# A change to a kernel

A Trainium2 kernel in raw Bass. Each change is traced through the code before it is run; then its result is given, and at the end why.

## The inputs

From the reference program:

~~~python
D_MODEL = 1024
BATCH = 1
SEQ = 256
DEPTH = 2
MLA_HEADS = 8
MLA_Q_LORA = 512
MLA_KV_LORA = 256
MLA_NOPE = 128
MLA_ROPE = 64
MLA_V = 128
ROPE_THETA = 10000.0
DIFF_HEADS = 8
DIFF_HEAD_DIM = 64
D_FF_DENSE = 2816
N_EXPERTS = 8
TOP_K = 2
D_FF_EXPERT = 3584
Q_BLOCK = 128
EPS = 1e-6
N_DENSE = (DEPTH + 1) // 2
N_MOE = DEPTH // 2
W_CQ = MLA_Q_LORA
W_CKV = MLA_KV_LORA
W_KR = MLA_ROPE
W_DQ = DIFF_HEADS * 2 * DIFF_HEAD_DIM
W_DK = DIFF_HEADS * 2 * DIFF_HEAD_DIM
W_DV = DIFF_HEADS * 2 * DIFF_HEAD_DIM
D_IN = W_CQ + W_CKV + W_KR + W_DQ + W_DK + W_DV
MLA_OUT = MLA_HEADS * MLA_V
DIFF_OUT = DIFF_HEADS * 2 * DIFF_HEAD_DIM
kernel_name = "hybrid_mla_diffattn_gated_moe_encoder"
~~~

The reference program's inputs, by name, type and shape:

~~~text
x: float32 [1, 256, 1024]
positions: int32 [1, 256]
attn_norm_g: float32 [2, 1024]
w_in: float32 [2, 1024, 3904]
w_gate: float32 [2, 1024, 2048]
mla_q_norm_g: float32 [2, 512]
mla_kv_norm_g: float32 [2, 256]
mla_w_uq: float32 [2, 512, 1536]
mla_w_ukv: float32 [2, 256, 2048]
mla_qn_nope_g: float32 [2, 128]
mla_qn_rope_g: float32 [2, 64]
mla_kn_nope_g: float32 [2, 128]
mla_kn_rope_g: float32 [2, 64]
diff_qn_g: float32 [2, 64]
diff_kn_g: float32 [2, 64]
diff_lam_q1: float32 [2, 64]
diff_lam_k1: float32 [2, 64]
diff_lam_q2: float32 [2, 64]
diff_lam_k2: float32 [2, 64]
diff_subln_g: float32 [2, 128]
w_branch_a: float32 [2, 1024, 1024]
w_branch_b: float32 [2, 1024, 1024]
w_out: float32 [2, 1024, 1024]
ffn_norm_g: float32 [2, 1024]
dense_w_gate: float32 [1, 1024, 2816]
dense_w_up: float32 [1, 1024, 2816]
dense_w_down: float32 [1, 2816, 1024]
moe_w_router: float32 [1, 1024, 8]
moe_w_gate: float32 [1, 8, 1024, 3584]
moe_w_up: float32 [1, 8, 1024, 3584]
moe_w_down: float32 [1, 8, 3584, 1024]
~~~

## The kernel

This version passes the check below. Parts that the changes do not touch are left out, as marked.

~~~python
from contextlib import ExitStack
import numpy as np
import concourse.bass as bass
from concourse import mybir
F32 = mybir.dt.float32
F32R = mybir.dt.float32r
BF16 = mybir.dt.bfloat16
U32 = mybir.dt.uint32
I32 = mybir.dt.int32
ALU = mybir.AluOpType
ACT = mybir.ActivationFunctionType
AX = mybir.AxisListType
P = 128
T = 256
TT = T // P
D = 1024
DB = D // P
DEPTH = 2
HEADS = 8
QLB, KLB = 4, 2
ROPE = 64
HALF = ROPE // 2
# ... lines 23 to 25 left out
EXPERTS = 8
EXP_CHUNKS = 3584 // 512
CAP = P
MAX_ROUNDS = -(-T // CAP)
TWO_PI_HI, TWO_PI_MID = 6.28125, 0.0019350051879882812
TWO_PI_LO = float(2 * np.pi - 6.28125 - 0.0019350051879882812)
PI_IN = 3.1415925
ROUND = 12582912.0
LAMBDA_INIT = [0.8 - 0.6 * float(np.exp(-0.3 * l)) for l in range(DEPTH)]
def columns(*parts):
    at, n = {}, 0
    for name, width in parts:
# ... lines 38 to 47 stand in the diff
PIECES = dict(cq=(0, 3), kv=(1, 2), dq0=(4, 5), dk0=(6, 7), qr=(8,), v=(9,), qn0=(10,), kn=(11,),
              dv0=(12, 13), qn1=(14,), dq1=(15, 16), dv1=(17, 18), dk1=(19, 20), g0=(21, 22), g1=(23, 24), g2=(25, 26),
              g3=(27, 28), a0=(29, 30), a1=(31, 32), b0=(33, 34), b1=(35, 36), o=(37, 38, 39, 40))
# ... lines 51 to 58 left out
PRE = 2 * ATT_PIECES + len(DENSE)
PIECE = 2048
# ... lines 61 to 70 left out
CHUNKS = ("kv", "cq", "dq0", "dk0", "qr", "qn0", "kn0", "kn1", "qn1", "dq1", "dk1")
# ... lines 72 to 77 left out
BANKS = ("proj0", "proj1", "proj2", "score0", "score1", "trans0", "trans1", "ctx")
def bank_table():
    jobs, used = {}, {b: 0 for b in BANKS}
    def put(l, bank, *names):
        for name in names:
            jobs[l, name] = (bank, used[bank])
            used[bank] += 1
    def turns(l, which):
        put(l, "trans0", which + "0")
        put(l, "score0", which + "1")
        put(l, "trans0", which + "2")
        put(l, "score1", which + "3")
    for l in range(DEPTH):
# ... lines 91 to 96 stand in the diff
        put(l, "score1", "dq0.1", "v0.1", "v1.1", "kn0.1")
        for h in range(HEADS):
            put(l, f"score{h % 2}", f"S{h}")
        for d in range(HEADS):
            put(l, "score0", f"E{d}.0")
            put(l, "score1", f"E{d}.1")
# ... lines 103 to 140 left out
JOBS, MOE_START = bank_table()
# ... lines 142 to 146 left out
def along(k, rnd, per_rnd, e=0, per_e=0):
    v = k
    for reg, per in ((rnd, per_rnd), (e, per_e)):
        v = v + reg * per if isinstance(reg, int) else reg * per + v
    return v
def first_round(rnd):
    return isinstance(rnd, int) and rnd == 0
def gran(k, rnd, e=0):
    return along(k, rnd, GRANS, e, PER_EXPERT)
def step_no(c, rnd, e=0):
    return along(c, rnd, EXPERTS * EXP_CHUNKS, e, EXP_CHUNKS)
def step_use(name, s, rnd, e=0):
# ... lines 159 to 172 stand in the diff
        def place(name, shape, at, dt=F32):
            return nc.alloc_sbuf_tensor_at(name, [P] + shape, dt, offset=at)
        top = [SBUF_AT]
        def keep(name, shape, dt=F32):
            t = place(name, shape, top[0], dt)
            n = 4
            for s in shape:
                n *= s
# ... lines 181 to 187 stand in the diff
        eps = keep("eps", [1])
        mx, nmx, sums, rcp = (keep(n, [12]) for n in ("mx", "nmx", "sums", "rcp"))
        ss, ms, ry, rq = (keep(n, [STAT_COLS]) for n in ("ss", "ms", "ry", "rq"))
        ssx, msx, epsx, rsx, rqx = (keep(n, [2 * DEPTH, TT]) for n in ("ssx", "msx", "epsx", "rsx", "rqx"))
        rt = keep("rt", [6, TT, EXPERTS])
        sc1 = keep("sc1", [8, TT])
        back = keep("back", [5, 2, TT])
        back_at = keep("back_at", [2, TT], U32)
# ... lines 196 to 201 left out
        w_next, w_now = keep("w_next", [1]), keep("w_now", [1])
        idx = keep("idx", [1], U32)
        selb = keep("selb", [TT * EXPERTS], BF16)
        x_tok = keep("x_tok", [TT, D])
# ... lines 206 to 209 left out
        base = top[0]
        K = 1024
# ... lines 212 to 223 left out
        gates = place("gates", [TT, 2 * D], base + 44 * K)
        qrT = place("qrT", [HEADS // 2, T], base + 60 * K)
        v_mla = place("v_mla", [TT, D], base + 64 * K)
        ob = place("ob", [TT, D], base + 64 * K)
        hT_hi, hT_lo = (place(n, [DB, T], base + at * K, F32R) for n, at in (("hT_hi", 72), ("hT_lo", 80)))
        obT_hi, obT_lo = (place(n, [DB, T], base + at * K, F32R) for n, at in (("obT_hi", 72), ("obT_lo", 80)))
        oaT_hi, oaT_lo = (place(n, [DB, T], base + at * K, F32R) for n, at in (("oaT_hi", 88), ("oaT_lo", 96)))
# ... lines 231 to 236 stand in the diff
        rspare = place("rspare", [512], base + 109 * K + 512)
        junk = place("junk", [D], base + 109 * K + 512, BF16)
        lamv = place("lamv", [DEPTH, 4, 64], base + 44 * K)
# ... lines 240 to 243 left out
        ang, revs = (place(n, [TT, HALF], base + at * K) for n, at in (("ang", 52), ("revs", 53)))
# ... lines 245 to 253 left out
        grow = place("grow", [D], base + 32 * K)
        y_sent = place("y_sent", [D], base + 32 * K)
        y_hi = place("y_hi", [D], base + 32 * K, F32R)
        he_hi, he_lo = (place(n, [DB, CAP], base + at * K, F32R) for n, at in (("he_hi", 84), ("he_lo", 88)))
        hidT_hi, hidT_lo = (place(n, [4, CAP], base + at * K, F32R) for n, at in (("hidT_hi", 92), ("hidT_lo", 94)))
        hidT_end = [place(n, [4, CAP], base + at * K, F32R) for n, at in (("hidT_end_hi", 84), ("hidT_end_lo", 86))]
# ... lines 260 to 265 stand in the diff
        y_lo = place("y_lo", [D], base + 108 * K, F32R)
        zeros = place("zeros", [D], base + 108 * K)
        junk_r = place("junk_r", [D], base + 84 * K, BF16)
        ps = {b: ctx.enter_context(nc.psum_tensor(f"ps_{b}", [P, 2 * T], F32)) for b in BANKS}
        full = {b: sem(f"{b}_full") for b in BANKS}
        free = {b: sem(f"{b}_free") for b in BANKS}
# ... lines 272 to 276 left out
        piece_lo = sem("piece_lo")
        hi_used = sem("hi_used")
        piece_used = sem("piece_used")
# ... lines 280 to 286 stand in the diff
        angle_ready = sem("angle_ready")
        sin_ready = sem("sin_ready")
        lam_dot = sem("lam_dot")
# ... lines 290 to 342 left out
        y_hi_ready = sem("y_hi_ready")
# ... lines 344 to 353 left out
        gran_done = sem("gran_done")
# ... lines 355 to 359 left out
        y_ready = sem("y_ready")
# ... lines 361 to 374 left out
        def zbuf_before(l, name):
# ... lines 376 to 378 left out
            before = CHUNKS[i % len(CHUNKS)]
            return JOBS[i // len(CHUNKS), "KR" if before == "kv" else before + "b"]
        def table(which, k, t, n, half=slice(0, ROPE)):
            ap = tabs[:, which, k, t, half]
            return ap.unsqueeze(1).broadcast_to((P, n, ap.shape[-1]))
# ... lines 384 to 387 left out
        def x_count(l, which):
            return {(0, 0): 0, (0, 1): 4, (1, 0): 8, (1, 1): 12}[l, which]
# ... lines 390 to 398 stand in the diff
                if g >= RAW:
# ... lines 400 to 407 stand in the diff
            for dst, src in ((lamv[:], lam_vecs), (posr[:], pos_row), (posc[:], pos_col)):
                sp.dma_start(dst, src).then_inc(pos_in, 16)
# ... lines 410 to 412 left out
            sp.wait_ge(piece_used, at + 32)
            sp.dma_start(grow[:], ffn_row).then_inc(row_in, 16)
            sp.dma_start(wr[:], w_router).then_inc(row_in, 16)
            def fill(n, src):
                sp.dma_start(w_raw[n], src).then_inc(gran_full[n], 16)
            freed = [at + 32] * 4 + [at + 36, at + 37, at + 38] + [at + 40] * 4 + [at + 39, at + 40, at + 41]
            for n in range(WS):
                sp.wait_ge(piece_used, freed[n])
                fill(n, w_exp[n])
            sp.wait_ge(htok_ready, TT)
            sp.dma_start(h_rows.rearrange("(t p) d -> p t d", p=P), htok[:]).then_inc(rows_stored, 16)
            def one(arr, i):
                return arr[bass.ds(i, 1)].rearrange("a p n -> p (a n)")
            def refill(i, rnd):
                for n in range(WS):
                    sp.wait_ge(gran_done, along(n + 1 - WS, rnd, GRANS, i, WS))
# ... lines 429 to 431 left out
            sp.wait_ge(rounds_ready, 1)
            n = sp.value_load(nrnd[0:1, 0:1], min_val=1, max_val=MAX_ROUNDS)
            with sp.If(n > 1):
# ... lines 435 to 437 left out
                for half in range(2):
                    for t in range(TT):
                        sp.wait_ge(rows_out[t][half], MAX_ROUNDS)
            for half in range(2):
                for t in range(TT):
                    cols = slice(half * 512, (half + 1) * 512)
                    sp.wait_ge(rows_out[t][half], 1)
                    sp.dma_start(out[t * P:(t + 1) * P, cols], x_tok[:, t, cols]).then_inc(out_sent, 16)
            sp.wait_ge(out_sent, TT * 2 * 16)
        @block.tensor
        def _(pe):
            owed = []
            def release(sem_):
                owed.append(sem_)
# ... lines 452 to 457 left out
            def take(bank, n):
                pe.wait_ge(free[bank], n + 1)
                return ps[bank]
            def open_(l, name):
                return take(*JOBS[l, name])
            def mm(o, lhsT, rhs, k, n):
                m = nc.tensor.matmul(o, lhsT, rhs, start=(k == 0), stop=(k == n - 1))
                if k < n - 1:
                    pay(m)
                return m
            def three(o, x_h, x_l, w_h, w_l, first, last):
                m = nc.tensor.matmul(o, x_h, w_h, start=first, stop=False)
                pay(m)
                m2 = nc.tensor.matmul(o, x_l, w_h, start=False, stop=False)
                return m2, nc.tensor.matmul(o, x_h, w_l, start=False, stop=last)
            def product(l, job, g, t, x, k0, nk, w, c0=0, pitch=None, first=False, last=False, ends=False):
                bank, n = JOBS[l, job]
                o = take(bank, n) if first else ps[bank]
                x_h, x_l = x
# ... lines 477 to 483 left out
                if last:
                    m.then_inc(full[bank], 1)
# ... lines 486 to 491 left out
            def turn(l, job, srcs):
# ... lines 493 to 495 left out
                    m = nc.tensor.transpose(o[:, b * P:(b + 1) * P], src, c_("ident"))
                    if b < len(srcs) - 1:
                        pay(m)
                m.then_inc(full[bank], 1)
            def warm(l, job, n):
                bank, k = JOBS[l, job]
                o = take(bank, k)
                for i in range(n):
                    m = nc.tensor.transpose(o[:, 0:P], c_("ident"), c_("ident"))
# ... lines 505 to 510 stand in the diff
                if l == 0 and name == "x":
                    pe.wait_ge(x_in[min(j, 2)], 16)
# ... lines 513 to 516 left out
                turn(l, f"{name}{j}", blocks_of(x_tok, (2 * j, 2 * j + 1)))
# ... lines 518 to 527 left out
            def attention(l):
# ... lines 529 to 535 left out
                def first_piece():
                    for part, ready in enumerate((first_lo, piece_lo)):
                        pe.wait_ge(ready, 1)
                        pe.wait_ge(h_ready, 2 * part + 2)
                        for t in range(TT):
                            product(l, f"cq.{t}", at, t, h, 2 * part, 2, 512, 2 * part * 512, first=part == 0,
                                    ends=part == 1 and t == TT - 1)
# ... lines 543 to 559 left out
                def pair_scores(u):
# ... lines 561 to 567 left out
                    for q in range(TT):
                        for v, o, r in pair:
                            m = mm(o[:, q * T:(q + 1) * T], qrT[r, v // 2, q * P:(q + 1) * P], krT[r, :], TT + q, 4)
                            if q == TT - 1:
                                m.then_inc(full[JOBS[l, f"S{v}"][0]], 1)
                def scores(u):
                    d = u - HEADS
                    pe.wait_ge(operand, nth(OPERANDS, l, f"dk{d // 4}b"))
                    for c in range(2):
                        bank, _ = JOBS[l, f"E{d}.{c}"]
# ... lines 578 to 581 left out
                        m.then_inc(full[bank], 1)
# ... lines 583 to 590 left out
                def weigh(u):
                    pe.wait_ge(probT_ready, l * 2 * HEADS + u + 1)
                    o = open_(l, f"C{u}")
                    if u < HEADS:
                        pe.wait_ge(value, nth(VALUES, l, f"v{u // 4}.1"))
                        for k in range(TT):
                            m = mm(o[:, 0:T], blk(v_mla[:, k], u), probT[:, u % 2, k], k, TT)
                    else:
                        d = u - HEADS
                        pe.wait_ge(value, nth(VALUES, l, f"dv{d // 4}.1"))
                        for q in range(TT):
                            for k in range(TT):
                                m = mm(o[:, q * P:(q + 1) * P], probT[:, u % 2, k, q * P:(q + 1) * P],
                                       blk(v_diff[:, k], d), k, TT)
# ... lines 605 to 611 stand in the diff
                    proj("cq", 0, 0)
                    turn_x(l, "x", 2)
                    turn_x(l, "x", 3)
# ... lines 615 to 708 left out
                def out_(part, c, t):
# ... lines 710 to 712 left out
                    product(l, f"o{c}.{t}", g, t, mgT, 4 * part, 4, 512, first=part == 0, last=part == 1,
                            ends=t == TT - 1)
# ... lines 715 to 729 left out
            def dense(l):
                def in_(m, c, part, t):
# ... lines 732 to 734 left out
                    if c < FF_CHUNKS - 1:
                        product(l, f"ff{m}{c}.{t}", g, t, h, 4 * part, 4, 512, first=part == 0, last=part == 1,
                                ends=t == TT - 1)
# ... lines 738 to 787 left out
            def route(l):
# ... lines 789 to 801 left out
                m.then_inc(full["trans1"], 1)
# ... lines 803 to 806 left out
                E = EXPERTS
# ... lines 808 to 810 left out
                mm(o[:, 2 * E:4 * E], ranks[:, 1], selb[:, 0:2 * E], 0, 1).then_inc(full["proj2"], 1)
            def gather(bank_value):
                pe.wait_ge(rows_gained, 1)
                pe.wait_ge(gather_ready, 1)
                for half, bank in enumerate(("ctx", "trans1")):
# ... lines 816 to 820 left out
                    m.then_inc(full[bank], 1)
            def turn_rows(number, bank_value):
                pe.wait_ge(herow_in, number)
                for half, bank in enumerate(("ctx", "trans1")):
# ... lines 825 to 827 left out
                        m = nc.tensor.transpose(o[:, b * CAP:(b + 1) * CAP], herow[:, c:c + P], c_("ident"))
                    m.then_inc(full[bank], 1)
            def slot_columns(ready, value):
                pe.wait_ge(weights_ready, ready)
                o = take("proj2", value)
                for t in range(TT):
                    m = mm(o[:, 0:2], G[:, t], pair[:, t], t, TT)
                m.then_inc(full["proj2"], 1)
            def scatter_matrix(value):
                o = take("proj2", value)
                for t in range(TT):
                    m = nc.tensor.transpose(o[:, t * P:(t + 1) * P], G[:, t], c_("ident"))
# ... lines 840 to 847 stand in the diff
                    m = nc.tensor.matmul(o, a_hi, w_h, start=first, stop=False)
                    if owed:
                        m.then_inc(owed.pop(0), 1)
                    nc.tensor.matmul(o, a_lo, w_h, start=False, stop=False)
                    return nc.tensor.matmul(o, a_hi, w_l, start=False, stop=last)
                def granule(k, e):
                    pe.wait_ge(gran_lo, gran(k + 1, rnd, e))
                    return w_hi[k % HS][:], w_low[k % WS]
                def project(m_, s, e):
                    o = take(f"proj{m_}", step_use(f"proj{m_}", s, rnd, e))
                    for half in range(2):
                        if m_ == 0 and s % EXP_CHUNKS == 0:
                            pe.wait_ge(he_ready, along(2 * (s // EXP_CHUNKS) + half + 1, rnd, 2 * EXPERTS, e, 2))
                        h, lo_ = granule(first_gran(s) + 2 * m_ + half, e)
# ... lines 862 to 865 left out
                        if half == 0:
                            m.then_inc(gran_done, 1)
                    m.then_inc(full[f"proj{m_}"], 1)
# ... lines 869 to 871 left out
                def turn(s, e):
                    pe.wait_ge(hid_ready, step_use("hid", s + 1, rnd, e))
                    o = take("trans0", step_use("trans0", s, rnd, e))
                    for f in range(4):
                        m = nc.tensor.transpose(o[:, f * CAP:(f + 1) * CAP], hid_e[:, f * P:(f + 1) * P], c_("ident"))
                        if owed and f < 3:
                            m.then_inc(owed.pop(0), 1)
                    m.then_inc(full["trans0"], 1)
                def down(s, k0, e):
                    c = s % EXP_CHUNKS
                    if c == 0:
                        for b in range(2):
# ... lines 884 to 889 stand in the diff
                            turn(s + 1, e)
                        order = [(k, b) for k in range(2) for b in range(2)]
                        if half and c == EXP_CHUNKS - 1:
                            order = [(k, b) for b in range(2) for k in range(2)]
                        for k, b in order:
                            f = half * 2 + k
                            at_ = slice(k * D + b * 512, k * D + (b + 1) * 512)
                            m = three(ps[f"score{b}"][:], x_h[:, f], x_l[:, f], h[:, at_], lo_[:, at_],
                                      c == 0 and f == 0, c == EXP_CHUNKS - 1 and f == 3)
                            if c == EXP_CHUNKS - 1 and f == 3:
                                m.then_inc(full[f"score{b}"], 1)
                        if half == 0 or c < EXP_CHUNKS - 1:
                            m.then_inc(gran_done, 1)
# ... lines 903 to 930 left out
                for s in range(2, EXP_CHUNKS):
                    step(s, last)
                    if s == 3:
                        scatter_matrix(bank_use("proj2", EXPERTS, rnd))
                down(EXP_CHUNKS - 1, first_gran(EXP_CHUNKS), last)
# ... lines 936 to 944 stand in the diff
                if l % 2 == 0:
                    dense(l)
# ... lines 947 to 956 left out
        def _(act):
            def fresh(bank, n):
                act.wait_ge(full[bank], n + 1)
                return ps[bank]
            def of(l, name):
                return fresh(*JOBS[l, name])
            def gave(l, name):
                act.drain().then_inc(free[JOBS[l, name][0]], 1)
# ... lines 965 to 990 left out
            def row_squares(l, which):
                if (l, which) == (0, 0):
                    for part in range(3):
                        act.wait_ge(x_in[part], 16)
# ... lines 995 to 1002 left out
                roots(rsx[:, n], [(ssx[:, n], rsx[:, n], D, eps[:, 0:1])]).then_inc(xs_ready, 1)
            def sums_of(l, *names):
                parts = []
# ... lines 1006 to 1019 left out
                roots(ry[:, STAT[names[0]][0]:STAT[names[-1]][1]], parts).then_inc(squared, 1)
# ... lines 1021 to 1027 left out
            def roots_of(l, name):
# ... lines 1029 to 1032 left out
                parts = []
# ... lines 1034 to 1037 left out
                roots(ry[:, a:b], parts).then_inc(squared, 1)
# ... lines 1039 to 1313 left out
            def scatter_matrix(value):
                o = fresh("proj2", value)
                A(S[:], o[:, 0:T], ACT.Copy).then_inc(scatter_ready, 1)
                act.drain().then_inc(free["proj2"], 1)
            def experts(rnd):
                def high(k, e):
                    n = k % WS
                    act.wait_ge(gran_full[n], along((k // WS + 1) * 16, rnd, GRANS // WS * 16, e, PER_EXPERT // WS * 16))
                    if k >= HS or not first_round(rnd):
                        act.wait_ge(gran_done, gran(k + 1 - HS, rnd, e))
                    A(w_hi[k % HS][:], w_raw[n], ACT.Copy).then_inc(gran_hi, 1)
                def silu_of_gate(s, e):
                    o = fresh("proj0", step_use("proj0", s, rnd, e))
                    act.wait_ge(hid_ready, step_use("hid", s, rnd, e))
                    A(silu_e[:], o[:], ACT.Silu).then_inc(silu_ready, 1)
                    act.drain().then_inc(free["proj0"], 1)
                def turned(s, e):
                    o = fresh("trans0", step_use("trans0", s, rnd, e))
                    x_h = hidT_end[0] if isinstance(e, int) and e and s == EXP_CHUNKS - 1 else hidT_hi
# ... lines 1333 to 1343 stand in the diff
                    if s:
                        high(down0, e)
                    if s == EXP_CHUNKS + 1:
# ... lines 1347 to 1368 left out
                if first_round(rnd):
                    act.wait_ge(rsx_ready, 2 * DEPTH)
# ... lines 1371 to 1379 left out
                for s in range(2, EXP_CHUNKS):
                    step(s, last, s < EXP_CHUNKS - 1)
                    if s == 3:
                        scatter_matrix(bank_use("proj2", EXPERTS, rnd))
                turned(EXP_CHUNKS - 1, last)
# ... lines 1385 to 1394 stand in the diff
                    dense(l)
                else:
                    act.preload_act_table_set(exp_ln)
                    route(l)
            act.preload_act_table(ACT.Silu)
            act.wait_ge(full["trans1"], MOE_START["trans1"])
            act.wait_ge(full["proj2"], MOE_START["proj2"])
# ... lines 1402 to 1408 left out
        def _(dve):
            V = nc.vector
            def fresh(bank, n):
                dve.wait_ge(full[bank], n + 1)
                return ps[bank]
            def of(l, name):
                return fresh(*JOBS[l, name])
            def gave(l, name):
                dve.drain().then_inc(free[JOBS[l, name][0]], 1)
# ... lines 1418 to 1421 left out
            def lo(g):
# ... lines 1423 to 1426 left out
                V.tensor_tensor(low[g % RAW][:, 0:w], raw[g % RAW][:, 0:w], high[g % HIGH][:, 0:w].bitcast(F32),
                                ALU.subtract).then_inc(piece_lo, 1)
# ... lines 1429 to 1432 left out
            def turned_x(l, name, j):
# ... lines 1434 to 1436 left out
                for b in range(2):
                    k = 2 * j + b
                    V.scalar_tensor_tensor(hT_lo[:, k], o[:, b * T:(b + 1) * T],
                                           g_(l, "ffn" if which else "attn", k), hT_hi[:, k].bitcast(F32),
                                           ALU.mult, ALU.subtract).then_inc(h_ready, 1)
# ... lines 1442 to 1513 left out
            def turned_lat(l, job, at, n):
                o = of(l, job)
                dve.wait_ge(lat_hi_ready, l * (KLB + QLB) + at + n)
                for b in range(n):
                    i = at + b
                    gain = g_(l, "kv_lat", i) if i < KLB else g_(l, "q_lat", i - KLB)
                    V.scalar_tensor_tensor(lat_lo[:, i], o[:, b * T:(b + 1) * T], gain, lat_hi[:, i].bitcast(F32),
                                           ALU.mult, ALU.subtract).then_inc(lat_ready, 1)
# ... lines 1522 to 1528 left out
                V.tensor_copy(pair[:, :, 1], c_("row_no"))
                for t in range(TT):
                    V.tensor_scalar(ang[:, t], c_("inv_freq"), poscf[:, t:t + 1], None, ALU.mult)
# ... lines 1532 to 1566 left out
            def attention(l):
                at = ATT_AT[l]
                def top(u):
# ... lines 1570 to 1578 left out
                    slope = c_("slope")[:, d:d + 1]
                    for c in range(2):
                        o = of(l, f"E{d}.{c}")
                        V.scalar_tensor_tensor(dprob[:, d % 2, c].rearrange("p a b -> p (a b)"),
                                               dist[:].rearrange("p a b -> p (a b)"), slope, o[:], ALU.mult, ALU.add)\
                            .then_inc(free[f"score{c}"], 1)
# ... lines 1585 to 1707 left out
                def low_ob(j):
                    o = of(l, f"ob{j}")
                    dve.wait_ge(ob_hi_ready, l * DB + 2 * j + 2)
                    for b in range(2):
                        k = 2 * j + b
                        V.scalar_tensor_tensor(obT_lo[:, k], o[:, b * T:(b + 1) * T], g_(l, "sub"),
                                               obT_hi[:, k].bitcast(F32), ALU.mult, ALU.subtract).then_inc(ob_ready, 1)
# ... lines 1715 to 1769 left out
            def first_low(k):
                dve.wait_ge(gran_hi, k + 1)
                V.tensor_tensor(w_low[k], w_raw[k], w_hi[k][:].bitcast(F32), ALU.subtract).then_inc(gran_lo, 1)
# ... lines 1773 to 1829 left out
            def route(l):
# ... lines 1831 to 1834 left out
                E = EXPERTS
# ... lines 1836 to 1863 left out
                        V.scalar_tensor_tensor(sc[:, t], src[:, t], sc1[:, m_, t:t + 1], c_("first_wins"),
                                               ALU.is_equal, ALU.mult)
# ... lines 1866 to 1869 left out
                        V.tensor_scalar(onehot[:, t], c_("first_wins"), sc1[:, f_, t:t + 1], None, ALU.is_equal)
# ... lines 1871 to 1873 left out
                dve.drain().then_inc(free["trans1"], 1)
# ... lines 1875 to 1897 left out
            def count_rounds(l):
                E = EXPERTS
# ... lines 1900 to 1913 left out
                    m = V.tensor_scalar(G[:, t], c_("slot_no"), slots_of[:, t, bass.ds(e, 1)], None, ALU.is_equal)
# ... lines 1915 to 1922 left out
                    m = V.tensor_scalar(G[:, t], c_("slot_no"), slots_of[:, t, 0:1], rsx[:, n, t:t + 1], ALU.is_equal,
                                        ALU.mult)
# ... lines 1925 to 1932 left out
            def slot_columns(value):
                o = fresh("proj2", value)
                V.tensor_copy(idx[:], o[:, 1:2]).then_inc(idx_ready, 1)
                V.tensor_copy(w_next[:], o[:, 0:1])
                dve.drain().then_inc(free["proj2"], 1)
            def weights_on():
# ... lines 1939 to 1951 stand in the diff
                    h = he_hi[:, half * 4:half * 4 + 4].rearrange("p a b -> p (a b)")
                    m = V.tensor_tensor(he_lo[:, half * 4:half * 4 + 4].rearrange("p a b -> p (a b)"),
                                        ps[bank][:], h.bitcast(F32), ALU.subtract)
                    m.then_inc(he_ready, 1)
                    dve.drain().then_inc(free[bank], 1)
# ... lines 1957 to 1962 left out
                        V.tensor_tensor(rt[:, 5, t], onehot[:, t], c_("first_wins"), ALU.mult)
# ... lines 1964 to 1983 left out
            def add_back(n, number):
                dve.wait_ge(back_in, number(16 * (n + 1)))
                t = n // 2
                V.tensor_tensor(x_tok[:, t], x_tok[:, t], herow[:], ALU.add).then_inc(back_added, 1)
                dve.drain()
            def experts(rnd):
# ... lines 1990 to 1993 left out
                def turned(s, e):
                    dve.wait_ge(hidT_hi_ready, step_no(s + 1, rnd, e))
                    x_h, x_l = hidT_end if isinstance(e, int) and e and s == EXP_CHUNKS - 1 else (hidT_hi, hidT_lo)
# ... lines 1997 to 1999 left out
                    dve.drain().then_inc(free["trans0"], 1)
                def hidden(s, e):
# ... lines 2002 to 2004 left out
                    dve.drain().then_inc(free["proj1"], 1)
                def step(s, e, more_steps=True):
# ... lines 2007 to 2009 left out
                    if s == EXP_CHUNKS + 1:
                        dve.wait_ge(y_hi_ready, along(2, rnd, 2 * EXPERTS, e, 2))
# ... lines 2012 to 2064 left out
                for s in range(2, EXP_CHUNKS):
                    step(s, last, s < EXP_CHUNKS - 1)
                    if s > 2:
                        add_back(s - 3, lambda n: along(n, rnd, 2 * TT * 16))
# ... lines 2069 to 2076 stand in the diff
                place8 = slots_of[:, :, 0:EXPERTS]
# ... lines 2078 to 2087 stand in the diff
                    dense(l)
                else:
                    route(l)
# ... lines 2091 to 2096 left out
        def _(pool):
            G_ = nc.gpsimd
            def tables(l):
                a, _ = CONST["rope_g"]
# ... lines 2101 to 2126 left out
            for l in range(DEPTH):
# ... lines 2128 to 2134 left out
                pool.wait_ge(full[bank], n + 1)
# ... lines 2136 to 2160 left out
            def gather_rows(rnd, e):
                pool.wait_ge(idx_ready, along(1, rnd, EXPERTS, e, 1))
                pool.wait_ge(he_ready, along(0, rnd, 2 * EXPERTS, e, 2))
                G_.indirect_dma_start(herow[:], None, h_rows, bass.IndirectOffsetOnAxis(ap=idx[:, 0:1], axis=0))\
                    .then_inc(herow_in, 16)
            def store_rows(rnd, e):
                pool.wait_ge(y_hi_ready, along(2 * e + 2, rnd, 2 * EXPERTS))
                pool.dma_start(y_rows[e * CAP:(e + 1) * CAP, :], y_sent[:]).then_inc(y_stored, 16)
            def fetch_back(rnd):
                pool.wait_ge(back_ready, along(1, rnd, 1))
                pool.wait_ge(he_ready, along(2 * EXPERTS, rnd, 2 * EXPERTS))
                pool.wait_ge(y_stored, along(16 + 16 * STORED, rnd, 16 * STORED))
                for n in range(2 * TT):
                    t, k = n // 2, n % 2
                    if n:
                        pool.wait_ge(back_added, along(n, rnd, 2 * TT))
# ... lines 2177 to 2180 left out
            for e in range(1, EXPERTS):
                gather_rows(0, e)
                if e == 1:
                    G_.memset(zeros[0:1, :], 0.0).then_inc(zeros_set, 1)
                    pool.wait_ge(zeros_set, 1)
                    pool.dma_start(y_rows[ZERO_ROW:ZERO_ROW + 1, :], zeros[0:1, :]).then_inc(y_stored, 16)
# ... lines 2187 to 2190 left out
            with pool.If(n > 1):
                with pool.Fori(1, n) as rnd:
                    pool.wait_ge(back_added, along(0, rnd, 2 * TT))
                    for e in range(EXPERTS):
                        gather_rows(rnd, e)
# ... lines 2196 to 2207 stand in the diff
    put("row_no", p[:, None] + P * np.arange(TT))
    put("first_wins", np.arange(EXPERTS, 0, -1)[None])
    freq = np.float32(10000.0) ** (-np.arange(HALF, dtype=np.float32) / np.float32(HALF))
    put("inv_freq", freq[None])
    put("slope", -(2.0 ** -(np.arange(1, HEADS + 1))) * (1 / DIFF_SCALE))
    put("rope_g", np.stack([f["mla_qn_rope_g"], f["mla_kn_rope_g"]], axis=1).reshape(1, -1))
    return c
def layout(a):
    f = {k: np.asarray(v) for k, v in a.items()}
    L = DEPTH
# ... lines 2218 to 2222 left out
        return cols(np.concatenate([v, v], axis=1))
    gains = np.concatenate([cols(f["attn_norm_g"]), cols(f["ffn_norm_g"]), cols(f["mla_q_norm_g"]),
                            cols(f["mla_kv_norm_g"]), cols(f["mla_qn_nope_g"]), cols(f["mla_kn_nope_g"]),
                            twice(f["diff_qn_g"]), twice(f["diff_kn_g"]), cols(f["diff_subln_g"])], axis=2)
    lam = np.stack([f["diff_lam_q1"], f["diff_lam_k1"], f["diff_lam_q2"], f["diff_lam_k2"]], axis=1)
    w_pre = np.zeros((PRE, P, PIECE), np.float32)
    def put(g, w):
        w = w.reshape(P, -1)
        w_pre[g, :, 0:w.shape[1]] = w
# ... lines 2232 to 2260 left out
    w_router = kp(f["moe_w_router"][0]).reshape(P, -1)
    E, C = EXPERTS, EXP_CHUNKS
    g, u = (np.moveaxis(kp(f[n][0]).reshape(E, P, 2, 4, C, 512), (4, 2), (1, 2)).reshape(E * C, 2, P, GRAN)
            for n in ("moe_w_gate", "moe_w_up"))
    d = f["moe_w_down"][0].reshape(E * C, 2, 2, P, D).transpose(0, 1, 3, 2, 4).reshape(E * C, 2, P, GRAN)
    stream = [g[0], u[0]]
    for n in range(1, E * C):
        stream += [g[n], u[n], d[n - 1]]
# ... lines 2269 to 2276 stand in the diff
    from concourse.bass_utils import run_bass_kernel_spmd
    nc = bacc.Bacc("TRN2", target_bir_lowering=False, num_devices=1)
    arrays = {f"in_{k}": np.ascontiguousarray(v) for k, v in layout(inputs).items()}
    args = [nc.dram_tensor(k, v.shape, mybir.dt.from_np(v.dtype), kind="ExternalInput").ap() for k, v in arrays.items()]
    out = nc.dram_tensor("out_rows", (T, D), F32, kind="ExternalOutput").ap()
    h_rows = nc.dram_tensor("h_rows", (T, D), F32).ap()
    y_rows = nc.dram_tensor("y_rows", (ZERO_ROW + 1, D), F32).ap()
# ... lines 2284 to 2286 left out
~~~

## The check

Each version is built for the chip and then run in the instruction-level simulator with its race detector on. The run must end, and the outputs must be finite and agree with the reference within bounds. A version can fail by a data race, a semaphore race, a deadlock, NaN or inf, wrong values, a read of memory that it has not written, or a refusal by the build. The simulator fills memory that was never written with NaN and refuses most reads of bytes that still belong to an earlier tile.

## Change 1, to the kernel above

~~~diff
--- before.py
+++ after.py
@@ -38,10 +38,10 @@
         at[name] = (n, n + width)
         n += width
     return at, n
-CONST, CONST_COLS = columns(("ident", P), ("slope", HEADS), ("inv_freq", HALF), ("rope_g", DEPTH * 2 * ROPE),
-                            ("before", P), ("ones", P), ("slot_no", CAP), ("first_wins", EXPERTS), ("row_no", TT))
 GAIN, GAIN_COLS = columns(("attn", DB), ("ffn", DB), ("q_lat", QLB), ("kv_lat", KLB), ("qn", 1), ("kn", 1),
                           ("dq", 1), ("dk", 1), ("sub", 1))
+CONST, CONST_COLS = columns(("ident", P), ("gains", DEPTH * GAIN_COLS), ("slope", HEADS), ("inv_freq", HALF), ("rope_g", DEPTH * 2 * ROPE),
+                            ("before", P), ("ones", P), ("slot_no", CAP), ("first_wins", EXPERTS), ("row_no", TT))
 STAT, STAT_COLS = columns(("kv", TT), ("kr", TT), ("cq", TT), ("dq0", 16), ("dk0", 16), ("qr", 16), ("qn0", 8),
                           ("kn0", 8), ("kn1", 8), ("qn1", 8), ("dq1", 16), ("dk1", 16), ("ob", 16))
 GROUP = dict(kv=256, kr=64, cq=512, dq0=64, dk0=64, qr=64, qn0=128, kn0=128, kn1=128, qn1=128, dq1=64, dk1=64, ob=128)
@@ -91,6 +91,8 @@
         turns(l, "x")
         put(l, "proj0", "cq.0", "qr.0", "kn1.0")
         put(l, "proj1", "cq.1", "qr.1", "kn1.1")
+        if l == 0:
+            put(l, "proj2", "blank")
         put(l, "proj2", "kv.0", "dk0.0", "qn0.0", "dv0.0")
         put(l, "ctx", "kv.1", "dk0.1", "qn0.1", "dv0.1", *(f"C{u}" for u in range(2 * HEADS)), "b0.1", "o1.0")
         put(l, "score0", "dq0.0", "v0.0", "v1.0", "kn0.0")
@@ -159,14 +161,15 @@
     return step_no(MOE_START.get(name, 0) + s, rnd, e)
 def first_gran(s):
     return 6 * s - 2 if s else 0
-MOE_USES = dict(ctx=(10, 1), trans1=(10, 1), proj2=(9, 1), score0=(8, 1), score1=(8, 1))
+MOE_USES = dict(ctx=(9, 1), trans1=(9, 1), proj2=(10, 1), score0=(9, 1), score1=(8, 1))
+COMBINED = ((("ctx", EXPERTS), ("trans1", EXPERTS)), (("score0", EXPERTS), ("proj2", EXPERTS + 1)))
 STORED = EXPERTS - 1
 ZERO_ROW = STORED * CAP
 def bank_use(bank, k, rnd, e=0):
     per_rnd, per_e = MOE_USES[bank]
     return along(MOE_START[bank] + k, rnd, per_rnd, e, per_e)
 SBUF_AT = 16512
-def build(nc, x_rows, pos_row, pos_col, const, gains, lam_vecs, w_pre, ffn_row, w_router, w_exp, out, h_rows, y_rows):
+def build(nc, x_rows, pos_row, pos_col, const, lam_vecs, w_pre, ffn_row, w_router, w_exp, out, h_rows, y_rows):
     with ExitStack() as ctx:
         def sem(name):
             return ctx.enter_context(nc.semaphore(name))
@@ -181,7 +184,7 @@
             top[0] += -(-n // 32) * 32
             return t
         cst = keep("cst", [CONST_COLS])
-        gn = keep("gn", [DEPTH, GAIN_COLS])
+        gn = place("gn", [DEPTH, GAIN_COLS], SBUF_AT + 4 * CONST["gains"][0])
         lams = keep("lams", [DEPTH, 8])
         poscf = keep("poscf", [TT])
         marks = keep("marks", [8])
@@ -231,6 +234,7 @@
         mgT_hi, mgT_lo = (place(n, [DB, T], base + at * K, F32R) for n, at in (("mgT_hi", 88), ("mgT_lo", 96)))
         lat_hi, lat_lo = (place(n, [KLB + QLB, T], base + at * K, F32R) for n, at in (("lat_hi", 88), ("lat_lo", 96)))
         krT = place("krT", [T], base + 104 * K)
+        blank = place("blank", [P], base + 104 * K)
         dist = place("dist", [TT, T], base + 105 * K)
         tabs = place("tabs", [2, 2, TT, ROPE], base + 107 * K)
         cs = place("cs", [2, TT, HALF], base + 109 * K)
@@ -260,6 +264,7 @@
         silu_e, hid_e = place("silu_e", [4 * P], base + 96 * K), place("hid_e", [4 * P], base + 98 * K)
         G = place("G", [TT, CAP], base + 100 * K)
         S = place("S", [T], base + 102 * K, F32R)
+        S32 = place("S32", [T], base + 102 * K)
         htok = place("htok", [TT, D], base + 104 * K)
         ranks = place("ranks", [2, P], base + 76 * K, BF16)
         herow = place("herow", [D], base + 104 * K)
@@ -280,7 +285,7 @@
         ident_in = sem("ident_in")
         x_in = [sem(f"x_in{n}") for n in range(3)]
         const_in = sem("const_in")
-        gains_in = sem("gains_in")
+        blank_set = sem("blank_set")
         pos_in = sem("pos_in")
         row_in = sem("row_in")
         eps_set = sem("eps_set")
@@ -390,9 +395,10 @@
         block = ctx.enter_context(nc.Block())
         @block.sync
         def _(sp):
-            a, b = CONST["ident"]
+            a, b = CONST["ident"][0], CONST["gains"][1]
             sp.dma_start(cst[:, a:b], const[:, a:b]).then_inc(ident_in, 16)
             rows = x_rows.rearrange("(t p) d -> p t d", p=P)
+            sp.dma_start(x_tok[:, :, 256:512], rows[:, :, 256:512]).then_inc(x_in[1], 16)
             sp.dma_start(raw[0][:, 0:PIECE // 2], w_pre[0, :, 0:PIECE // 2]).then_inc(first_full, 16)
             sp.dma_start(raw[0][:, PIECE // 2:], w_pre[0, :, PIECE // 2:]).then_inc(piece_full[0], 16)
             def load(g):
@@ -400,8 +406,8 @@
                     sp.wait_ge(piece_used, g - RAW + 1)
                 w = width(g)
                 sp.dma_start(raw[g % RAW][:, 0:w], w_pre[g, :, 0:w]).then_inc(piece_full[g % RAW], 16)
+            sp.dma_start(x_tok[:, :, 512:], rows[:, :, 512:]).then_inc(x_in[2], 16)
             load(1)
-            sp.dma_start(x_tok[:, :, 512:], rows[:, :, 512:]).then_inc(x_in[2], 16)
             load(2)
             load(3)
             sp.dma_start(cst[:, b:], const[:, b:]).then_inc(const_in, 16)
@@ -505,6 +511,14 @@
                     if i == n - 2:
                         m.then_inc(full[bank], 1)
                 m.then_inc(free[bank], 1)
+            def multiply_blank(n, ends=False):
+                bank, _ = JOBS[0, "blank"]
+                for i in range(n):
+                    m = nc.tensor.matmul(ps[bank][:, 0:P], blank[:], blank[:], start=True, stop=True)
+                    if ends and i == n - 2:
+                        m.then_inc(full[bank], 1)
+                if ends:
+                    m.then_inc(free[bank], 1)
             def blocks_of(rows, blocks):
                 return [rows[:, t, k * P:(k + 1) * P] for k in blocks for t in range(TT)]
             def turn_x(l, name, j):
@@ -605,7 +619,9 @@
                     m.then_inc(full["ctx"], 1)
                 if l == 0:
                     turn_x(l, "x", 0)
+                    multiply_blank(4)
                     turn_x(l, "x", 1)
+                    multiply_blank(16, True)
                     first_piece()
                 else:
                     pe.wait_ge(h_ready, h_count(l, 0, 4))
@@ -840,8 +856,12 @@
                 m.then_inc(full["proj2"], 1)
             def combine(t, half, bank, value):
                 o = take(bank, value)
-                for n, y in enumerate((y_hi, y_lo)):
-                    m = mm(o[:], S[:, t * P:(t + 1) * P], y[:, half * 512:(half + 1) * 512], n, 2)
+                c = slice(half * 512, (half + 1) * 512)
+                if half == 0:
+                    for n, y in enumerate((y_hi, y_lo)):
+                        m = mm(o[:], S[:, t * P:(t + 1) * P], y[:, c], n, 2)
+                else:
+                    m = mm(o[:], S32[:, t * P:(t + 1) * P], y_sent[:, c], 0, 1)
                 m.then_inc(full[bank], 1)
             def experts(rnd):
                 def three(o, a_hi, a_lo, w_h, w_l, first, last):
@@ -884,6 +904,19 @@
                             take(f"score{b}", bank_use(f"score{b}", s // EXP_CHUNKS, rnd, e))
                     pe.wait_ge(hid_turned, step_no(s + 1, rnd, e))
                     x_h, x_l = hid_parts(s, e)
+                    if isinstance(e, int) and e and c == EXP_CHUNKS - 1:
+                        parts = [granule(k0 + half, e) for half in range(2)]
+                        for b in range(2):
+                            for f in range(4):
+                                h, lo_ = parts[f // 2]
+                                at_ = slice(f % 2 * D + b * 512, f % 2 * D + (b + 1) * 512)
+                                m = three(ps[f"score{b}"][:], x_h[:, f], x_l[:, f], h[:, at_], lo_[:, at_],
+                                          False, f == 3)
+                                if b and f == 1:
+                                    m.then_inc(gran_done, 1)
+                            m.then_inc(full[f"score{b}"], 1)
+                        release(gran_done)
+                        return
                     for half in range(2):
                         h, lo_ = granule(k0 + half, e)
                         if half and isinstance(e, int) and e and s == EXP_CHUNKS - 2:
@@ -936,9 +969,15 @@
                 settle()
                 pe.wait_ge(scatter_ready, along(1, rnd, 1))
                 for half in range(2):
-                    pe.wait_ge(y_ready, along(1 + half, rnd, 2))
-                    for t, bank in enumerate(("ctx", "trans1")):
-                        combine(t, half, bank, bank_use(bank, EXPERTS + half, rnd))
+                    if half == 0:
+                        pe.wait_ge(y_ready, along(1, rnd, 1))
+                    else:
+                        pe.wait_ge(y_hi_ready, along(2 * EXPERTS, rnd, 2 * EXPERTS))
+                    for t, (bank, k) in enumerate(COMBINED[half]):
+                        combine(t, half, bank, bank_use(bank, k, rnd))
+            pe.wait_ge(blank_set, 1)
+            open_(0, "blank")
+            multiply_blank(12)
             pe.wait_ge(ident_in, 16)
             for l in range(DEPTH):
                 attention(l)
@@ -1333,11 +1372,11 @@
                     A(x_h[:].rearrange("p a b -> p (a b)"), o[:], ACT.Copy).then_inc(hidT_hi_ready, 1)
                 def outputs(e):
                     act.wait_ge(y_stored, along(16, rnd, 16 * STORED, e, 16))
-                    y = y_hi if isinstance(e, int) else y_sent
                     for b in range(2):
+                        y = y_hi if isinstance(e, int) and b == 0 else y_sent
                         o = fresh(f"score{b}", bank_use(f"score{b}", 0, rnd, e))
                         A(y[:, b * 512:(b + 1) * 512], o[:], ACT.Identity, scale=w_now[:, 0:1]).then_inc(y_hi_ready, 1)
-                        if not isinstance(e, int):
+                        if not isinstance(e, int) or b:
                             act.drain().then_inc(free[f"score{b}"], 1)
                 def step(s, e, more_steps=True):
                     down0, next0 = first_gran(s) + 4, first_gran(s + 1)
@@ -1385,10 +1424,8 @@
                 outputs(last)
             rows = x_rows.rearrange("(t p) d -> p t d", p=P)
             nc.scalar.dma_start(x_tok[:, :, 0:256], rows[:, :, 0:256]).then_inc(x_in[0], 16)
-            nc.scalar.dma_start(gn[:], gains).then_inc(gains_in, 16)
-            nc.scalar.dma_start(x_tok[:, :, 256:512], rows[:, :, 256:512]).then_inc(x_in[1], 16)
             act.preload_act_table_set(exp_ln)
-            act.wait_ge(gains_in, 16)
+            act.wait_ge(ident_in, 16)
             for l in range(DEPTH):
                 attention(l)
                 if l % 2 == 0:
@@ -1939,13 +1976,11 @@
                 V.tensor_copy(w_now[:], w_next[:])
                 dve.drain()
             def low_outputs(number):
-                for b in range(2):
-                    dve.wait_ge(y_hi_ready, number(b + 1))
-                    half = slice(b * 512, (b + 1) * 512)
-                    m = V.scalar_tensor_tensor(y_lo[:, half], ps[f"score{b}"][:], w_now[:, 0:1],
-                                               y_hi[:, half].bitcast(F32), ALU.mult, ALU.subtract)
-                    m.then_inc(y_ready, 1)
-                    dve.drain().then_inc(free[f"score{b}"], 1)
+                dve.wait_ge(y_hi_ready, number(1))
+                half = slice(0, 512)
+                V.scalar_tensor_tensor(y_lo[:, half], ps["score0"][:], w_now[:, 0:1], y_hi[:, half].bitcast(F32),
+                                       ALU.mult, ALU.subtract).then_inc(y_ready, 1)
+                dve.drain().then_inc(free["score0"], 1)
             def gathered(value, halves=(0, 1)):
                 for half, bank in zip(halves, (("ctx", "trans1")[h] for h in halves)):
                     dve.wait_ge(he_hi_ready, value(half + 1))
@@ -2069,8 +2104,8 @@
                 turned(EXP_CHUNKS - 1, last)
                 low_outputs(lambda n: along(n, rnd, 2 * EXPERTS, last, 2))
                 for half in range(2):
-                    for t, bank in enumerate(("ctx", "trans1")):
-                        o = fresh(bank, bank_use(bank, EXPERTS + half, rnd))
+                    for t, (bank, k) in enumerate(COMBINED[half]):
+                        o = fresh(bank, bank_use(bank, k, rnd))
                         a = x_tok[:, t, half * 512:(half + 1) * 512]
                         V.tensor_tensor(a, a, o[:], ALU.add).then_inc(rows_out[t][half], 1)
                         dve.drain().then_inc(free[bank], 1)
@@ -2078,10 +2113,11 @@
                 dve.drain()
                 V.tensor_scalar(place8, place8, float(-CAP), None, ALU.add)
                 dve.drain()
+            V.memset(blank[:], 0.0).then_inc(blank_set, 1)
             V.memset(eps[:], EPS).then_inc(eps_set, 1)
             for n, s in enumerate(free.values()):
                 V.memset(marks[:, n:n + 1], 0.0).then_inc(s, 1)
-            dve.wait_ge(gains_in, 16)
+            dve.wait_ge(ident_in, 16)
             for l in range(DEPTH):
                 attention(l)
                 if l % 2 == 0:
@@ -2196,12 +2232,13 @@
                         if e:
                             store_rows(rnd, e - 1)
                     fetch_back(rnd)
-def constants(f):
+def constants(f, gains):
     c = np.zeros((P, CONST_COLS), np.float32)
     def put(name, a):
         c[:, CONST[name][0]:CONST[name][1]] = a
     p = np.arange(P)
     put("ident", np.eye(P))
+    put("gains", gains.reshape(P, -1))
     put("ones", 1.0)
     put("before", p[:, None] < p[None, :])
     put("slot_no", np.arange(CAP)[None])
@@ -2269,8 +2306,8 @@
     w_exp = np.concatenate(stream + [d[E * C - 1]], axis=0)
     pos = f["positions"]
     return dict(
-        x_rows=f["x"][0], pos_row=np.repeat(pos, P, axis=0), pos_col=pos.reshape(TT, P).T, const=constants(f),
-        gains=gains, lam_vecs=np.broadcast_to(lam[None], (P, L, 4, 64)), w_pre=w_pre,
+        x_rows=f["x"][0], pos_row=np.repeat(pos, P, axis=0), pos_col=pos.reshape(TT, P).T, const=constants(f, gains),
+        lam_vecs=np.broadcast_to(lam[None], (P, L, 4, 64)), w_pre=w_pre,
         ffn_row=np.broadcast_to(f["ffn_norm_g"][1][None], (P, D)), w_router=w_router, w_exp=w_exp)
 def kernel(**inputs):
     import concourse.bacc as bacc
~~~

### Trace

1. Hunks in order.
- CONST gains a "gains" field after "ident", and GAIN is defined first.
- bank_table: one extra proj2 job, "blank", for l == 0.
- MOE_USES: ctx and trans1 go 10→9, proj2 9→10, score0 8→9. COMBINED is new, and build loses `gains`.
- `gn` becomes an alias inside cst. `blank` is placed at base+104K and S32 at base+102K.
- gains_in is removed and blank_set added.
- SP: the first cst DMA covers ident+gains; x part 1 moves to SP, and x part 2 goes ahead of load(1).
- PE: multiply_blank, with calls around turn_x.
- PE: combine half 1 uses S32 and y_sent, and down has a special branch for the last chunk of the last expert. The waits before combine change, and there are 12 warming products at the start.
- ACT: outputs target and the freeing of score1; two DMAs removed; wait on ident_in.
- DVE: low_outputs handles half 0 only; the combine banks change; memset of blank; wait on ident_in.
- Host: constants(f, gains) and the layout dict.

2. Gains. GAIN_COLS = 8+8+4+2+1+1+1+1+1 = 27, so "gains" is 54 columns at 128..182. cst is the first `keep`, at SBUF_AT, so `SBUF_AT + 4 * CONST["gains"][0]` = 16512+512 is cst[:, 128]. Host side, `put("gains", gains.reshape(P, -1))` writes 54 columns in the [DEPTH, GAIN_COLS] order of gn. Does any gn reader run before the bytes land? The DMA `cst[:, a:b]` with a=0, b=182 raises ident_in by 16. ACT and DVE both do `wait_ge(ident_in, 16)` where they waited for gains_in, and the remainder `cst[:, b:]` keeps const_in. Closed.

3. Space. Old cst: 818 columns = 3272 B, kept as 3296, plus gn 216 B kept as 224, total 3520. New cst: 872 columns = 3488 B, already a multiple of 32. The base moves down by 32 bytes. build's argument order matches the dict without gains. Closed.

4. x loads. x_in[1] and x_in[2] still have one DMA each, and each covers the columns that `pe.wait_ge(x_in[min(j, 2)], 16)` expects: j=1 reads blocks 2 and 3, which are columns 256..511. load(1) waits on piece_used only for g >= RAW. No wait went away with the removed ACT lines except gains_in.

5. Blank job. DVE: `V.memset(blank[:], 0.0).then_inc(blank_set, 1)`. PE: `pe.wait_ge(blank_set, 1)`, then `open_(0, "blank")` is take("proj2", 0), waiting for free >= 1, which the marks memset gives. 12, 4 and 16 products follow, each with start=True into the same 128 columns. In the last call i=14 raises full to 1 and i=15 raises free to 2. kv.0 is now use 1: it waits for free >= 2, and its reader for full >= 2. Counts agree. Nobody reads the products, and TensorE writes land in issue order by the Trainium skill's PSUM page.

6. Do the bytes of blank (512 B at base+104K) clash with krT? krT holds turned key rows, so its writer needs the KR job, which PE runs after the 16th product. Matmuls complete in program order by the TensorE page, so that bank's full covers the reads of blank. dist starts at 105K. The placements on lines 240 to 243 are left out; no printed line puts another early buffer at 104K.

7. Bank counts per MoE round. ctx and trans1: 8 gathers + 1 combine = 9. proj2: 8 slot columns + scatter at k=8 + combine at k=9 = 10. score0: 8 experts + combine at k=8 = 9. score1: 8. These equal MOE_USES. In round 1, score0 expert e is start+9+e, right after round 0's nine. The proj2 start includes blank if MOE_START is built from `used`; JOBS and MOE_START come out of one call.

8. Frees. For the last expert ACT runs `if not isinstance(e, int) or b`: it frees score1 and not score0. DVE's low_outputs frees score0. That is one free each. The combine's score0 take at k=8 needs start+9 frees: start+1 from before, plus 8. proj2 k=9 needs 8 slot frees and ACT's scatter free on top of those from before. DVE frees both after its add. PE and DVE walk COMBINED in the same order: ctx, trans1, score0, proj2. No cycle.

9. Data of half 1. ACT, last expert: b=0 writes y_hi[:, 0:512] (y_hi_ready 15), and b=1 writes y_sent[:, 512:] (16). DVE waits for number(1) = 1+2*7 = 15, reads y_hi half 0, writes y_lo half 0 and raises y_ready once; PE waits for `along(1, rnd, 1)`. For half 1 PE waits for `along(2 * EXPERTS, ...)` = 16, which covers the y_sent write. Both y names share base+32K, and both halves are written before they are read. Before the write ACT waits for y_stored 16+7*16 = 128, which is 7 stores plus the zero row, so no store is still reading.

10. Legality of `mm(o[:], S32[...], y_sent[:, c], 0, 1)`: both operands fp32, 128 stationary columns, 512 moving columns, one bank of output. S holds zeros and ones from G, exact after ACT's F32R write, and reading the same bytes as fp32 gives the same values. PE waited for scatter_ready. With n=1 start and stop are both true. The full fp32 product replaces the hi/lo pair with no loss.

11. Does w_now get overwritten while ACT's b=1 still reads it, now that DVE no longer waits for 16? After ctx and trans1 DVE needs full of score0's combine, and PE issues that only after y_hi_ready 16. A later round's weights_on comes after that. Closed. The next round's y_sent write needs a score full raised after PE's combines. Closed as well.

12. parts waits for gran_lo 41 and then 42 (plus the expert and round bases). Can this hang? It now waits for granule 41 before any work on 40. high(41) needs gran_done 42-HS, and 40 granules (0..39) have their increment by then: down(5) increments both halves directly, and owed increments are paid in its products. ACT and DVE issue `turned(EXP_CHUNKS - 1, last)` immediately before outputs and low_outputs, so both granules' conversions come earlier in their queues. HS is left out, but a ring of six suffices.

13. Same branch, signals. b=0: f=0..3, then full score0. b=1: f=1 raises gran_done, and by then both column halves of granule 40 are used. f=3 raises full score1. Granule 41 is released into owed and paid by settle() before the scatter wait. Each matmul carries one increment: owed goes on the first product of three, these on the third. Slices f%2*D + b*512 match the old k*D + b*512. start is False, correct with c=6. ACT may read score0 while PE writes score1, a different bank.

14. Weighing. No fault was found. The riskiest new access is PE reading y_sent[:, 512:] and S32 for half 1. It is closed by `pe.wait_ge(y_hi_ready, along(2 * EXPERTS, rnd, 2 * EXPERTS))` with the scatter_ready wait. What remains uncertain is the unprinted placements near base+104K and any unprinted wait on y_ready. The forecast is a pass.

Verdict before the run: it passes the check (chance of passing: 87 in 100).

### Result

The version read memory that it had not written, or went out of bounds.

~~~text
RuntimeError: Attempt to read data for sbuf tensor gn_50 (id: 7) accessed memory that's potentially conflicting with
  - cst_49 (line 177, 
~~~

## Trying a fix

The message, cut after "(line 177,", says that a read through `gn_50` (id: 7) met bytes held by `cst_49`; line 177 is the allocation in `place`. `cst[:, a:b]` is loaded with a=0, b=182, so the gains in columns 128..182 are written as `cst`. The new `gn = place("gn", ...)` names those bytes as a second tensor that nothing writes before its first read. Step 2 proved address and arrival, not ownership; waiting on `ident_in` cannot change the owner. A repair must read the gains through `cst`: a view does so and keeps the single DMA. `S32` repeats the slip: ACT writes `S`, PE reads `S32`. A bitcast of `S` mends it. `y_sent[:, 512:]` differs, since ACT writes those bytes under that same name.

~~~diff
--- before.py
+++ after.py
@@ -185,5 +185,5 @@
             return t
         cst = keep("cst", [CONST_COLS])
-        gn = place("gn", [DEPTH, GAIN_COLS], SBUF_AT + 4 * CONST["gains"][0])
+        gn = cst[:, CONST["gains"][0]:CONST["gains"][1]].rearrange("p (l c) -> p l c", l=DEPTH)
         lams = keep("lams", [DEPTH, 8])
         poscf = keep("poscf", [TT])
@@ -265,5 +265,4 @@
         G = place("G", [TT, CAP], base + 100 * K)
         S = place("S", [T], base + 102 * K, F32R)
-        S32 = place("S32", [T], base + 102 * K)
         htok = place("htok", [TT, D], base + 104 * K)
         ranks = place("ranks", [2, P], base + 76 * K, BF16)
@@ -862,5 +861,5 @@
                         m = mm(o[:], S[:, t * P:(t + 1) * P], y[:, c], n, 2)
                 else:
-                    m = mm(o[:], S32[:, t * P:(t + 1) * P], y_sent[:, c], 0, 1)
+                    m = mm(o[:], S[:, t * P:(t + 1) * P].bitcast(F32), y_sent[:, c], 0, 1)
                 m.then_inc(full[bank], 1)
             def experts(rnd):
~~~

Both reads now go through the tensor that wrote the bytes, at unchanged addresses, with no change to a count or the space total. The left-out helper that indexes `gn` must accept a view with dimensions partition, layer, column; likely it does. A later fault could still show: `y_hi` and `y_sent` each own half of one buffer, and `blank` may meet an unprinted placement near 104K. These risks are moderate, so a pass is expected. Chance of passing: 80 in 100.

The patched version passed the check.

The run confirms that the patched version passes; it was not run on a chip. The patch quiets the check: addresses, transfers and waits are those of the failing version, and only the names through which bytes are read or written change. It gives up nothing of the change. That a repair must read the gains through `cst` was too strict: the version before the change passed with a DMA into `gn` itself. The `S` hunk was never tested alone, so its need is not proven. The forecast's remark on the helper that indexes `gn` guessed at left-out lines, as it said.

## Why change 1 failed

The deciding rule comes from the check and the message: for most reads, bytes must be read through the tensor that wrote them, or through a view of it, and a second allocation at the same address does not inherit them. Before the change, `gn` had storage of its own, filled by `nc.scalar.dma_start(gn[:], gains)`.

On a chip an operand is a start address with steps and counts (the Trainium skill, SBUF), and the full semaphore count of 16 means the data landed (DMA page). Only the checker objects; not run on a chip.

The trace in hindsight. Step 2 went wrong. It computed that the address of `gn` "is cst[:, 128]", matched the host layout and the `ident_in` wait, and wrote "Closed". It took equal addresses for one tensor, though `place` calls `nc.alloc_sbuf_tensor_at(name, ...)`, which creates a new one. Asking which line writes those bytes under the name `gn` would have shown the fault.

Step 10 makes the same error: "reading the same bytes as fp32 gives the same values" holds for the bytes, but ACT writes `A(S[:], o[:, 0:T], ACT.Copy)` and PE reads `S32`. That read would likely be refused too, though no run reached it; the patched version reads `S` with `.bitcast(F32)` instead. Step 14 named this read among the riskiest and closed it with semaphores alone.

Step 9's half of `y_sent` differs: it is written and read under one name, and the patched version passed with it unchanged. The sums of step 3 (3520 and 3488 bytes), the bank counts of step 7 and the value 128 in step 9 recount correctly.

To carry over. When a change lays a new allocation over bytes that another tensor's DMA or instruction fills, check that some line writes them under the new name before the first read; a view of the writer's tensor passed this check where a second allocation did not, and a `bitcast` of the writer's tensor passed too.
